# A change to a kernel

A Trainium2 kernel in raw Bass. Each change is traced through the code before it is run; then its result is given, and at the end why.

## The inputs

From the reference program:

~~~python
D_MODEL = 1024
BATCH = 1
SEQ = 128
DEPTH = 2
DEC_BATCH = 1
DEC_SEQ = 256
PAST_LEN = 128
GRID_W = 64
EPS = 1e-6
NEG_INF = -1e30
N_HEADS = 8
N_KV_HEADS = 2
GQA_GROUP = N_HEADS // N_KV_HEADS
HEAD_DIM = 64
ATTN_WIDTH = N_HEADS * HEAD_DIM
KV_WIDTH = N_KV_HEADS * HEAD_DIM
WINDOW = 128
BLOCK = 128
ROPE_THETA = 10000.0
SSD_HEADS = 8
SSD_HEADDIM = 64
SSD_WIDTH = SSD_HEADS * SSD_HEADDIM
SSD_GROUPS = 2
D_STATE = 64
BC_WIDTH = SSD_GROUPS * D_STATE
D_CONV = 5
CHUNK = 128
XBC_WIDTH = SSD_WIDTH + 2 * BC_WIDTH
MIX_WIDTH = ATTN_WIDTH + SSD_WIDTH
IN_WIDTH = ATTN_WIDTH + 2 * KV_WIDTH + XBC_WIDTH + SSD_WIDTH + 2 * SSD_HEADS
N_EXPERTS = 16
N_EXPERT_GROUPS = 4
EXPERTS_PER_GROUP = N_EXPERTS // N_EXPERT_GROUPS
TOP_K = 2
D_FF = 256
kernel_name = 'hybrid_diffusion_ssd_swa_moe_step'
~~~

The reference program's inputs, by name, type and shape:

~~~text
x_prompt: float32 [1, 128, 1024]
x_sample: float32 [1, 256, 1024]
cache_k: float32 [1, 2, 128, 2, 64]
cache_v: float32 [1, 2, 128, 2, 64]
state_ssm: float32 [1, 2, 2, 8, 64, 64]
c: float32 [1, 1024]
c_ctx: float32 [1024]
norm1_w: float32 [2, 1024]
norm2_w: float32 [2, 1024]
final_norm_w: float32 [1024]
w_ada: float32 [2, 1024, 6144]
b_ada: float32 [2, 6144]
w_in: float32 [2, 1024, 2064]
conv_w: float32 [2, 5, 768]
conv_b: float32 [2, 768]
attn_sink: float32 [2, 8]
dt_bias: float32 [2, 2, 8]
a_log: float32 [2, 2, 8]
d_skip: float32 [2, 8]
ssd_norm_w: float32 [2, 512]
w_out: float32 [2, 1024, 1024]
w_router: float32 [1024, 16]
router_bias: float32 [16]
w_gate: float32 [2, 16, 1024, 256]
w_up: float32 [2, 16, 1024, 256]
w_down: float32 [2, 16, 256, 1024]
~~~

## The kernel

This version passes the check below. Parts that the changes do not touch are left out, as marked.

~~~python
import concourse.bass as bass
from concourse import mybir
from contextlib import ExitStack
import numpy as np
P = 128
DM = 1024
KT = DM // P
DEPTH = 2
NT = 3
H = 8
HD = 64
KVH = 2
# ... lines 13 to 16 left out
XM = 6
TAPS = 5
PADW = 392
CONVW = PADW - (TAPS - 1)
# ... lines 21 to 25 left out
SMALL = 18
# ... lines 27 to 33 stand in the diff
def hybrid_step(nc, x_prompt, x_sample, cache_k, cache_v, state_ssm, c, c_ctx, norm1_w, norm2_w,
                final_norm_w, w_ada, b_ada, w_in, conv_w, conv_b, attn_sink, dt_bias, a_log, d_skip,
                ssd_norm_w, w_out, w_router, router_bias, w_gate, w_up, w_down, rope_cos, rope_sin,
# ... lines 37 to 42 left out
    with ctx:
        def sb(name, *shape):
            return ctx.enter_context(nc.sbuf_tensor(name, [P, *shape], fp32))
        def sem(name):
            return ctx.enter_context(nc.semaphore(name))
# ... lines 48 to 50 left out
        mixed = xn
# ... lines 52 to 56 left out
        pT = rot[:, :, 0:NT * P]
# ... lines 58 to 61 left out
        conv = sb("conv", XM, CONVW)
# ... lines 63 to 66 left out
        gm = ssd[:, 0:12 * P].rearrange("p (d t g c) -> p d t g c", d=2, t=NT, g=2)
        init_st, next_st, final_st = (ssd[:, 12 * P + i * 512:12 * P + (i + 1) * 512].rearrange("p (d c) -> p d c", d=2)
                             for i in range(3))
        qT = sb("qT", NT, 4, P)
        kT = sb("kT", 4, P)
        work = sb("work", 4, 512)
# ... lines 73 to 79 left out
        ident = sb("ident", P)
# ... lines 81 to 92 left out
        prm_rows = work[:, 0, 0:P]
# ... lines 94 to 101 stand in the diff
        wdt = sb("wdt", DEPTH, KT, 2 * H)
        vec = sb("vec", DEPTH, 16 + 16 + 8 + 8)
# ... lines 104 to 135 left out
        bank = [ctx.enter_context(nc.psum_tensor(f"bank{i}", [P, 512], fp32)) for i in range(8)]
        landed = [sem(f"landed{i}") for i in range(SLOTS)]
        s_rows, s_x, s_small, s_state = sem("rows_landed"), sem("x_landed"), sem("small_landed"), sem("state_landed")
        s_snw, s_fnw = sem("snw_landed"), sem("fnw_landed")
        s_const = sem("consts_made")
# ... lines 141 to 147 stand in the diff
        s_q, s_kv, s_xbc, s_z = sem("q_mm"), sem("kv_mm"), sem("xbc_mm"), sem("z_mm")
        s_qc, s_kvc, s_xbcc, s_zc, s_dtr = (sem(n) for n in (
            "q_copied", "kv_copied", "xbc_copied", "z_silu", "dt_raw"))
        s_rope, s_qtr, s_qTc, s_conv, s_silu = (sem(n) for n in (
            "rope_done", "q_transposed", "qT_copied", "conv_done", "xbc_silu"))
# ... lines 153 to 160 stand in the diff
        s_sto, s_stoc, s_yoff, s_cdec, s_seg, s_dexp, s_scm, s_y = (sem(n) for n in (
            "state_out_transposed", "state_out_copied", "yoff_mm", "decay_rows", "seg_made", "decay_exp",
            "decay_scores", "y_mm"))
        s_yv, s_yt, s_yp, s_gss, s_grs, s_ssd = (sem(n) for n in (
            "y_skip_made", "yoff_scaled", "y_summed", "gated_sumsq", "gated_rstd", "ssd_done"))
        s_dg, s_gb, s_gbc = sem("diag_made"), sem("gate_mm"), sem("gate_copied")
        s_mt, s_mA, s_mD, s_o, s_oc, s_x1 = (sem(n) for n in (
            "mixed_transposed", "mixT_by_act", "mixT_by_dve", "out_mm", "out_gated", "x_updated"))
        s_r, s_re, s_gate = sem("router_mm"), sem("router_exp"), sem("gates_made")
        s_fin, s_x2 = sem("moe_gated"), sem("moe_added")
        s_iota, s_sel, s_pos, s_posm, s_oh, s_idm, s_idx, s_yidx = (sem(n) for n in (
            "iotas_made", "experts_chosen", "positions_mm", "positions_made", "onehot_made", "ids_mm",
            "slot_tokens_made", "result_rows_made"))
        s_bt, s_btc, s_h = sem("h_transposed_back"), sem("h_rows_copied"), sem("h_rows_stored")
        gathered = [sem(f"gathered{i}") for i in range(4)]
        s_tx, s_xgc, s_gu, s_sil, s_hid, s_th, s_htc, s_dn, s_yc = (sem(n) for n in (
# ... lines 177 to 181 left out
        s_rounds, o_pass, o_step, o_rows, o_add, o_c, o_pos, o_sel, o_c0 = (sem(n) for n in (
            "rounds_counted", "over_passed", "over_step", "over_rows", "over_added", "over_results", "over_positions", "over_column", "over_ids_copied"))
        o_oh, o_idm, o_idx, o_w, o_g, o_tx, o_xgc, o_gu, o_sil, o_hid, o_th, o_htc, o_dn, o_yc, o_yst = (
            sem("over_" + n) for n in ("onehot", "ids_mm", "idx", "weights", "gathered", "xg_transposed",
                                       "xgT_copied", "gate_up_mm", "silu", "hid", "hid_transposed",
                                       "hidT_copied", "down_mm", "y_copied", "y_stored"))
        s_y_out, s_yst, s_out = sem("final_made"), sem("y_stored"), sem("stored")
        def slot(u):
            return ring[:, u % SLOTS, :].rearrange("p (k n) -> p k n", k=KT)
        def bc(v, w):
            return v.unsqueeze(2).broadcast_to([v.shape[0], v.shape[1], w])
        def rep(v, n):
            return v.unsqueeze(1).broadcast_to([v.shape[0], n, v.shape[1]])
        def heads(v, n=H):
            return v.rearrange("p (h c) -> p h c", h=n)
        def tile_at(t):
            return (0, 132, 260)[t]
# ... lines 199 to 207 stand in the diff
            more = eng.value_load(rounds[0:1, l:l + 1], min_val=0, max_val=MORE)
# ... lines 209 to 220 left out
        block = ctx.enter_context(nc.Block())
# ... lines 222 to 237 stand in the diff
                for dst, src in parts:
                    sp.dma_start(dst, src).then_inc(landed[s], 16)
            def columns(u, w):
                v = w.rearrange("(k p) n -> p k n", p=P)
                if u >= SLOTS:
                    sp.wait_ge(*used(u - SLOTS))
                load(u % SLOTS, [(slot(u)[:, 4 * i:4 * i + 4, :], v[:, 4 * i:4 * i + 4, :]) for i in range(2)])
            def expert_unit(l, e, j, s):
# ... lines 246 to 249 left out
                else:
                    load(s, [(ring[:, s, i * 2 * DM:(i + 1) * 2 * DM].rearrange("p (f n) -> p f n", f=2),
# ... lines 252 to 261 stand in the diff
                with sp.Fori(1, E // 4) as i:
                    for s in range(SLOTS):
                        pair, k = divmod(s, 3)
# ... lines 265 to 282 left out
            for t in range(NT):
                sp.wait_ge(s_y_out, t + 1)
                dst = y_prompt[0] if t == 0 else y_sample[0, (t - 1) * P:t * P, :]
                sp.dma_start(dst, xn[:, t, :]).then_inc(s_yst, 16)
            sp.wait_ge(s_yst, 16 * NT)
            sp.wait_ge(s_out, 16 * STORES * DEPTH)
        @block.gpsimd
        def _(pool):
            n = [0]
            def step(ins):
                n[0] += 1
                ins.then_inc(s_pool, 1)
                pool.wait_ge(s_pool, n[0])
# ... lines 296 to 301 stand in the diff
            pool.iota(iota[:, 0:CAP], pattern=[[1, CAP]], base=0, channel_multiplier=0)
# ... lines 303 to 314 left out
            pool.affine_select(out=amask[:, 4, :], in_=amask[:, 4, :], compare_op=ALU.is_ge, fill=NEG, base=0,
                               pattern=[[-1, P]], channel_multiplier=1).then_inc(s_const, 1)
# ... lines 317 to 412 left out
        def _(act):
# ... lines 414 to 418 left out
            for dst, src in (
# ... lines 420 to 426 left out
                dma(dst, src).then_inc(s_rows, 16)
# ... lines 428 to 441 left out
            assert len(small) == SMALL
            for dst, src in small:
                dma(dst, src).then_inc(s_small, 16)
# ... lines 445 to 460 stand in the diff
                    act.wait_ge(s_x, 32)
                for t in range(NT):
                    if k % 2:
                        act.wait_ge(s_x1, 6 * l + 4 + t)
                        act.wait_ge(s_mt, KT * (l + 1))
# ... lines 466 to 471 left out
            def modulated(k):
                l, w = k // 2, k % 2
                act.wait_ge(s_amod, k + 1)
                for kt in range(0, KT, 2):
                    act.wait_ge(s_tr, KT * k + kt + 1)
# ... lines 477 to 481 left out
            def gate_copies(l, w):
                for k in range(4):
                    act.wait_ge(s_gb, 8 * l + 4 * w + k + 1)
                    if w and k == 0:
# ... lines 486 to 493 stand in the diff
                    act.wait_ge(s_q, NT * l + t + 1)
                    act.activation(qkv[:, t, 0:AW].rearrange("p (j a d) -> p a j d", a=2, d=HD),
                                   bank[t][:, :].rearrange("p (a j d) -> p a j d", a=2, d=HD),
                                   ACT.Copy).then_inc(s_qc, 1)
                act.wait_ge(s_zero, l + 1)
                for m in range(XM):
                    act.wait_ge(s_xbc, XM * l + m + 1)
                    b = bank[(6 + m) % 8]
                    act.activation(xpd[:, m, 2:2 + P], b[:, 0:P], ACT.Copy)
                    act.activation(xpd[:, m, 134:390], b[:, P:3 * P], ACT.Copy).then_inc(s_xbcc, 1)
                for t in range(NT):
                    act.wait_ge(s_z, NT * l + t + 1)
                    act.activation(mixed[:, t, 512:1024], bank[4 + t][:, :], ACT.Silu).then_inc(s_zc, 1)
# ... lines 507 to 509 left out
                for m in range(XM):
                    act.wait_ge(s_conv, XM * l + m + 1)
                    act.activation(conv[:, m, :], conv[:, m, :], ACT.Silu).then_inc(s_silu, 1)
# ... lines 513 to 519 stand in the diff
                act.wait_ge(s_dt1, 2 * l + 2)
                act.activation(dtw[:, :, :, :], dtv[:, :, :, :], ACT.Ln).then_inc(s_dt2, 1)
# ... lines 522 to 528 left out
                act.wait_ge(s_attn, NT * (l + 1))
                dma(snw, ssd_norm_w[l].partition_broadcast(P)).then_inc(s_snw, 16)
                for i in range(4):
                    act.wait_ge(s_xtr, 5 * l + i + 1)
                    dst = xs_tok[:, i, :] if i < NT else b_tok[:, :, :].rearrange("p t c -> p (t c)")
                    act.activation(dst, bank[i][:, 0:512 if i < NT else NT * P], ACT.Copy).then_inc(s_xtc, 1)
                act.wait_ge(s_xtr, 5 * l + 5)
                act.activation(init_st[:, :, :].rearrange("p d c -> p (d c)"), bank[4][:, :],
                               ACT.Copy).then_inc(s_stc, 1)
                act.wait_ge(s_cs, l + 1)
                act.activation(ecs[:, :, :, :], cs[:, :, :, :], ACT.Exp)
                act.activation(etot[:, :, :, :], tot[:, :, :, :], ACT.Exp)
                act.activation(wend[:, :, :, :], wend[:, :, :, :], ACT.Exp).then_inc(s_ecs, 1)
                act.wait_ge(s_sto, l + 1)
                act.activation(st_out, bank[2][:, :], ACT.Copy).then_inc(s_stoc, 1)
                act.wait_ge(s_stoc, l + 1)
                for d in range(2):
                    for jj in range(2):
                        dma(new_state[0, l, d].rearrange("(g j hh) p n -> j (hh p) g n", g=2, j=2)[jj],
                            st_out.rearrange("p (d j g n) -> p d j g n", d=2, j=2, g=2)[:, d, jj]
                            ).then_inc(s_out, 16)
# ... lines 550 to 555 stand in the diff
                    act.activation(hT[:, kt, :], bank[kt][:, 0:3 * P], ACT.Copy).then_inc(s_mA, 1)
# ... lines 557 to 561 left out
                for t in range(NT):
                    for hf in range(2):
                        act.wait_ge(s_bt, 6 * l + 2 * t + hf + 1)
                        act.activation(xn[:, t, hf * 512:(hf + 1) * 512], bank[1 + 2 * t + hf][:, :],
                                       ACT.Copy).then_inc(s_btc, 1)
# ... lines 567 to 609 left out
        def _(dve):
            n = [0]
            def step(ins):
                n[0] += 1
                ins.then_inc(s_dve, 1)
                dve.wait_ge(s_dve, n[0])
# ... lines 616 to 624 left out
            dve.tensor_copy(bada[:, :], bank[1][:, 0:96]).then_inc(s_bada, 1)
# ... lines 626 to 647 stand in the diff
                    dve.tensor_scalar(xn[:, t, :], x[:, t, :], rstd[:, k, t:t + 1], None,
                                      ALU.mult).then_inc(s_xn, 1)
            def modulated(k):
                l, w = k // 2, k % 2
                dve.wait_ge(s_amod, k + 1)
                for kt in range(1, KT, 2):
                    dve.wait_ge(s_tr, KT * k + kt + 1)
# ... lines 655 to 658 left out
            def gate_diags(l, w):
                for k in range(4):
# ... lines 661 to 664 left out
                        dve.wait_ge(s_out, 16 * STORES * (l + 1))
# ... lines 666 to 673 stand in the diff
                    dve.wait_ge(s_kv, NT * l + t + 1)
# ... lines 675 to 680 left out
                dve.scalar_tensor_tensor(out=flat(dtu), in0=flat(dtr), scalar=-1.0, in1=flat(dtr),
                                         op0=ALU.mult, op1=ALU.max).then_inc(s_dt1, 1)
                for m in range(XM):
                    dve.wait_ge(s_xbcc, XM * l + m + 1)
# ... lines 685 to 687 left out
                    for k in range(1, TAPS):
                        ins = dve.scalar_tensor_tensor(out=conv[:, m, :], in0=xpd[:, m, k:k + CONVW], scalar=tap(k),
# ... lines 690 to 704 left out
                for d in range(2):
                    ins = dve.tensor_tensor(da[:, d, :, :], dt[:, d, :, :],
# ... lines 707 to 725 left out
                for t in range(NT):
                    nk = P if t == 0 else 3 * P
                    for h in range(H):
# ... lines 729 to 732 left out
                        dve.tensor_copy(pT[:, h % 2, 0:nk], bank[3 + h % 2][:, 0:nk]).then_inc(s_pTc, 1)
# ... lines 734 to 737 left out
                    dve.wait_ge(s_es, NT * l + t + 1)
# ... lines 739 to 754 stand in the diff
                dve.tensor_copy(final_st[:, :, :].rearrange("p d c -> p (d c)"), bank[0][:, :]).then_inc(s_ctxs, 1)
                dve.wait_ge(s_stc, l + 1)
                dve.wait_ge(s_ecs, l + 1)
                for d, t in STATES[2:]:
                    for g in range(2):
                        r = slice(g * HD, (g + 1) * HD)
                        ins = dve.tensor_tensor(heads(next_st[r, d, :], 4), heads(init_st[r, d, :], 4),
# ... lines 762 to 765 left out
                dve.tensor_tensor(nx, nx, bank[1][:, :], ALU.add).then_inc(s_snx, 1)
                def seg(k):
# ... lines 768 to 774 left out
                    dve.tensor_scalar(work[:, k % 2, :], work[:, k % 2, :], 0.0, None, ALU.min).then_inc(s_seg, 1)
                def decayed(k):
# ... lines 777 to 780 left out
                    dve.tensor_tensor(heads(scT[:, k % 3, :], 4), heads(work[:, k % 2, :], 4),
                                      rep(gm[:, d, t, g, :], 4), ALU.mult).then_inc(s_scm, 1)
                def finish(t):
                    v = xs_tok[:, t, :]
# ... lines 785 to 797 stand in the diff
                            step(dve.tensor_tensor(heads(v, 2), heads(v, 2), work[:, 2:4, d * 256:(d + 1) * 256],
                                                   ALU.add))
                    z = mixed[:, t, 512:1024]
                    step(dve.tensor_tensor(z, v, z, ALU.mult))
                    for g in range(2):
                        zg = z[:, g * 256:(g + 1) * 256]
                        ins = dve.tensor_tensor_reduce(out=work[:, 2, g * 256:(g + 1) * 256], in0=zg, in1=zg, scale=1.0,
                                                       scalar=0.0, op0=ALU.mult, op1=ALU.add,
                                                       accum_out=gss[:, t, g:g + 1])
                    ins.then_inc(s_gss, 1)
                    dve.wait_ge(s_grs, NT * l + t + 1)
                    for g in range(2):
                        zg = z[:, g * 256:(g + 1) * 256]
                        ins = dve.scalar_tensor_tensor(out=zg, in0=zg, scalar=grs[:, t, g:g + 1],
                                                       in1=snw[:, g * 256:(g + 1) * 256],
                                                       op0=ALU.mult, op1=ALU.mult)
                    ins.then_inc(s_ssd, 1)
                dve.wait_ge(s_snw, 16 * (l + 1))
                seg(0)
                for k in range(12):
                    if k + 1 < 12:
                        seg(k + 1)
# ... lines 820 to 825 stand in the diff
                    dve.tensor_copy(hT[:, kt, :], bank[kt][:, 0:3 * P]).then_inc(s_mD, 1)
                dve.wait_ge(s_gbc, 8 * l + 4)
                for k in range(6):
                    hf, t = k // 3, k % 3
                    dve.wait_ge(s_o, 6 * l + k + 1)
# ... lines 831 to 990 left out
            dve.wait_ge(s_rstd, 2 * DEPTH + 1)
# ... lines 992 to 996 left out
        def _(pe):
            mm, tr = pe.matmul, pe.transpose
            pe.sem_inc(o_dn, 1)
            def arrived(u):
                pe.wait_ge(landed[u % SLOTS], 32 * (u // SLOTS + 1))
            pe.wait_ge(s_const, 1)
# ... lines 1003 to 1033 stand in the diff
                pe.wait_ge(s_hA, 4 * (k + 1))
                pe.wait_ge(s_hD, 4 * (k + 1))
            def gate_rows(l, w):
                for k in range(4):
# ... lines 1038 to 1041 left out
                    mm(bank[6 + k % 2][:, :], onesP, diag[:, :, :].rearrange("p a c -> p (a c)"),
# ... lines 1043 to 1053 stand in the diff
                for t in range(NT):
                    for kt in range(KT):
                        last = mm(bank[t][:, :], tok(kt, t), slot(u)[:, kt, :], start=kt == 0, stop=kt == KT - 1)
# ... lines 1057 to 1068 left out
                for m in range(XM):
                    v, col = (u + 1, 256 + m * P) if m < 2 else (u + 2, (m - 2) * P)
# ... lines 1071 to 1081 left out
                for t in range(NT):
                    if t < 2:
                        pe.wait_ge(s_kvc, NT * l + t + 2)
                    else:
                        pe.wait_ge(s_xbcc, XM * l + 1)
                    for kt in range(KT):
# ... lines 1088 to 1096 stand in the diff
                        pe.wait_ge(s_qc, NT * l + 1)
# ... lines 1098 to 1108 stand in the diff
                    if 8 * t + h >= 3:
                        pe.wait_ge(s_scc, k - 2)
                    r = slice(HD * (h // 4), HD * (h // 4 + 1))
                    keys = kT[r, 3:4, :] if t == 0 else kT[r, 0:3, :]
                    nk = P if t == 0 else 3 * P
                    mm(bank[(8 * t + h) % 3][:, 0:nk], qT[r, t, h % 4, :], keys.rearrange("p a c -> p (a c)"),
                       start=True, stop=True).then_inc(s_sc, 1)
# ... lines 1116 to 1121 stand in the diff
                    parts = 1 if t == 0 else 3
                    for h in range(H):
# ... lines 1124 to 1127 left out
                        for a in range(parts):
                            last = tr(bank[3 + h % 2][:, a * P:(a + 1) * P], probs[:, h, a * P:(a + 1) * P],
                                      ident[:, :])
# ... lines 1131 to 1142 stand in the diff
                for t in range(NT):
# ... lines 1144 to 1158 left out
                pe.wait_ge(s_da, l + 1)
                pe.wait_ge(s_attn, NT * (l + 1))
                for d in range(2):
# ... lines 1162 to 1174 stand in the diff
                    for g in range(2):
                        r = slice(g * HD, (g + 1) * HD)
                        last = mm(bank[k // 2][r, d * 256:(d + 1) * 256], b_tok[:, t, g * HD:(g + 1) * HD],
# ... lines 1178 to 1181 left out
                for i in range(4):
                    last = tr(bank[2][:, i * P:(i + 1) * P], final_st[:, i // 2, (i % 2) * P:(i % 2 + 1) * P],
                              ident[:, :])
# ... lines 1185 to 1199 stand in the diff
                        pe.wait_ge(s_seg, 12 * l + k - 1)
                    for h in range(4):
                        last = mm(bank[1 + k % 2][:, h * P:(h + 1) * P],
# ... lines 1203 to 1206 left out
                pe.wait_ge(s_snx, l + 1)
# ... lines 1208 to 1211 left out
                for p in range(6):
                    if p < 5:
# ... lines 1214 to 1232 stand in the diff
                    last.then_inc(s_mt, 1)
                pe.wait_ge(s_mA, 4 * (l + 1))
                pe.wait_ge(s_mD, 4 * (l + 1))
                for hf in range(2):
                    arrived(u + hf)
                    for t in range(NT):
                        for kt in range(KT):
# ... lines 1240 to 1246 stand in the diff
                        last = mm(bank[0][:, t * E:(t + 1) * E], tok(kt, t), wr[:, kt, :],
                                  start=kt == 0, stop=kt == KT - 1)
# ... lines 1249 to 1263 left out
                def slot_tokens(b, e, done):
                    for t in range(NT):
                        last = mm(bank[7 if e < 4 else 0][:, 64 + 2 * e:66 + 2 * e], onehot[:, b, t, :], tok_id[:, t, :],
                                  start=t == 0, stop=t == NT - 1)
                    last.then_inc(done, 1)
# ... lines 1269 to 1275 stand in the diff
                                  ident[:, :])
# ... lines 1277 to 1304 left out
                def second_half(e, j, i):
                    pe.wait_ge(s_htc, e + (E * l + 1))
                    pe.wait_ge(s_yc, 2 * e + (2 * E * l + 2))
                    if j % 2 == 0:
                        pe.wait_ge(landed[DN[j]], 32 * i + 32 * (turn + 1))
# ... lines 1310 to 1325 left out
                        second_half(e, j, i)
# ... lines 1327 to 1333 stand in the diff
                    pe.wait_ge(o_g, 16 * q + 16)
# ... lines 1335 to 1347 left out
def rope_tables():
    tokens, grid_w = 256, 64
    row = (np.arange(tokens) // grid_w).astype(np.float32)
    col = (np.arange(tokens) % grid_w).astype(np.float32)
# ... lines 1352 to 1359 left out
def kernel(**inputs):
# ... lines 1361 to 1367 left out
    for name, a in [(n, inputs[n]) for n in _INS] + [("rope_cos", cos), ("rope_sin", sin)]:
        a = _np.ascontiguousarray(a)
        arrays[f"in_{name}_dram"] = a
        args.append(nc.dram_tensor(f"in_{name}_dram", a.shape, _mybir.dt.from_np(a.dtype), kind="ExternalInput").ap())
    for i, shape in enumerate(_OUTS):
        args.append(nc.dram_tensor(f"out_{i}_dram", shape, _mybir.dt.float32, kind="ExternalOutput").ap())
# ... lines 1374 to 1376 left out
~~~

## The check

Each version is built for the chip and then run in the instruction-level simulator with its race detector on. The run must end, and the outputs must be finite and agree with the reference within bounds. A version can fail by a data race, a semaphore race, a deadlock, NaN or inf, wrong values, a read of memory that it has not written, or a refusal by the build. The simulator fills memory that was never written with NaN and refuses most reads of bytes that still belong to an earlier tile. The race detector takes semaphore waits and drains, with what follows from them, as order. Queue order serves between TensorE's matmuls and transposes, except in the row-tile case below; on another engine it does not order a compute instruction's write after an earlier compute instruction's read, whatever the distance. It also counts as data races, when nothing orders them, two engines on one PSUM bank and 32-partition quadrant, reads included; two matmuls from different row tiles of one tiling mode into one bank and quadrant; and two Pool instructions in which different Q7 cores both read or both write the same 16 partitions, the cores being counted from each operand's start partition. A wait on an engine's compute instruction covers its earlier compute instructions. Most reads of SBUF or PSUM bytes last written under another tensor's name are refused, padding included.

## Change 1, to the kernel above

~~~diff
--- before.py
+++ after.py
@@ -27,7 +27,22 @@
 SLOTS = 6
 UNIT = KT * 512
 ADA_U, IN_U, OUT_U, MOE_U = 12, 4, 2, 24
-LAYER_U = ADA_U + IN_U + OUT_U + MOE_U
+ADA_CUT = (4, 18, 24)
+ADA_BLK = 4
+ADA_PART = 14
+C0 = 2 * (ADA_PART - 1)
+ORDER = [("ada", j) for j in range(ADA_CUT[0])]
+IN_AT, OUT_AT, MOE_AT = [], [], []
+for _l in range(DEPTH):
+    IN_AT.append(len(ORDER))
+    ORDER += [("in", IN_U * _l + j) for j in range(IN_U)]
+    ORDER += [("ada", j) for j in range(ADA_CUT[_l], ADA_CUT[_l + 1])]
+    OUT_AT.append(len(ORDER))
+    ORDER += [("out", OUT_U * _l + j) for j in range(OUT_U)]
+    MOE_AT.append(len(ORDER))
+    assert len(ORDER) % SLOTS == 0
+    ORDER += [("moe", MOE_U * _l + j) for j in range(MOE_U)]
+ADA_AT = [ORDER.index(("ada", j)) for j in range(DEPTH * ADA_U)]
 EPS = 1e-6
 NEG = -1e30
 SCALE = HD ** -0.5
@@ -94,8 +109,9 @@
         bada_rows = work[:, 0, P:2 * P]
         prm = sb("prm", P)
         bada = sb("bada", 96)
-        cT = sb("cT", KT, 2)
-        ada_row = work[:, 2:4, :]
+        cpad = sb("cpad", C0 + KT * 2 * ADA_PART)
+        cT = cpad[:, C0:C0 + KT * 2 * ADA_PART].rearrange("p (k w) -> p k w", k=KT)[:, :, 0:2]
+        ada_row = qT[:, 1, :, :].rearrange("p a c -> p (a c)")
         modT = sb("modT", DEPTH, 48, 2)
         amod = sb("amod", 2 * DEPTH, KT, 2)
         wr = sb("wr", KT, E)
@@ -141,7 +157,8 @@
         s_pool, s_dve, s_act = sem("pool_step"), sem("dve_step"), sem("act_step")
         s_zero, s_ctxs, s_bada = sem("borders_zeroed"), sem("ctx_state_copied"), sem("bada_copied")
         s_prmT, s_prm, s_cT, s_a = sem("prm_transposed"), sem("prm_copied"), sem("c_silu"), sem("a_made")
-        s_ada, s_row, s_rowT, s_mod = sem("ada_mm"), sem("ada_row_copied"), sem("ada_transposed"), sem("mod_made")
+        s_ada, s_row, s_rowT, s_mod = (sem(n) for n in (
+            "ada_mm", "ada_rows_copied", "ada_transposed", "mod_made"))
         s_ss, s_rstd, s_xn, s_tr, s_hA, s_hD = (sem(n) for n in (
             "sumsq_made", "rstd_made", "xn_made", "xn_transposed", "hT_by_act", "hT_by_dve"))
         s_amod = sem("amod_made")
@@ -153,8 +170,8 @@
         s_sc, s_scc, s_nm, s_exp, s_es, s_ptr, s_pTc, s_pv, s_attn = (sem(n) for n in (
             "scores_mm", "scores_masked", "max_made", "exp_done", "sink_exp", "probs_transposed",
             "pT_copied", "pv_mm", "attn_done"))
-        s_dt1, s_dt2, s_da, s_cum, s_cs, s_ecs = (sem(n) for n in (
-            "dt_abs", "dt_ln", "da_made", "cumsum_mm", "cs_copied", "decays_made"))
+        s_dt1, s_dt2, s_da, s_cs, s_ecs = (sem(n) for n in (
+            "dt_abs", "dt_ln", "da_made", "cs_copied", "decays_made"))
         s_xtr, s_xtc, s_g, s_gm = sem("xs_transposed"), sem("xs_copied"), sem("g_mm"), sem("g_masked")
         s_xdt, s_xw, s_st, s_stc, s_snx = (sem(n) for n in (
             "xdt_made", "xw_made", "state_mm", "state_copied", "state_next"))
@@ -199,9 +216,14 @@
         def grp(t):
             return min(t, 1)
         STATES = ((0, 0), (1, 0), (0, 1), (1, 2))
-        YOFF_BANK = {(1, 0): 3, (1, 1): 4, (2, 0): 5, (2, 1): 0}
+        YOFF_BANK = (3, 4)
+        Y_BANK = (6, 5, 0)
+        PV_BANK = (5, 6, 5)
+        ADA_BANK = 7
+        g_psum = lambda g: bank[5][:, 96:96 + NT * P] if g else bank[6][:, 0:NT * P]
         STORES = 2 + 4
         onesP = one[:, 0:1].broadcast_to([P, P])
+        F0, F1, F2, F3, F4 = 100, 450, 500, 600, 900
         done_rounds = {}
         def overflow(eng, l, step, start=None, stop=None, end=None):
             eng.wait_ge(s_rounds, l + 1)
@@ -222,16 +244,15 @@
         @block.sync
         def _(sp):
             def used(u):
-                l, j = divmod(u, LAYER_U)
-                if j < ADA_U:
-                    return s_ada, ADA_U * l + j + 1
-                j -= ADA_U
-                if j < IN_U:
+                kind, n = ORDER[u]
+                if kind == "ada":
+                    return s_ada, n + 1
+                if kind == "in":
+                    l, j = divmod(n, IN_U)
                     return ((s_q, NT * (l + 1)), (s_xbc, XM * l + 2), (s_xbc, XM * (l + 1)), (s_z, NT * (l + 1)))[j]
-                j -= IN_U
-                if j < OUT_U:
-                    return s_o, 6 * l + 3 * j + 3
-                j -= OUT_U
+                if kind == "out":
+                    return s_o, 3 * n + 3
+                l, j = divmod(n, MOE_U)
                 pair, k = divmod(j, 3)
                 return (s_gu, E * l + 2 * pair + k + 1) if k < 2 else (s_dn, E * l + 2 * pair + 2)
             def load(s, parts):
@@ -252,10 +273,11 @@
                               w_down[l, e + i].rearrange("(f p) n -> p f n", p=P)) for i in range(2)])
             u = 0
             for l in range(DEPTH):
-                for units, w in ((ADA_U, w_ada), (IN_U, w_in), (OUT_U, w_out)):
-                    for j in range(units):
-                        columns(u, w[l, :, j * 512:(j + 1) * 512])
-                        u += 1
+                while u < MOE_AT[l]:
+                    kind, n = ORDER[u]
+                    w, units = {"ada": (w_ada, ADA_U), "in": (w_in, IN_U), "out": (w_out, OUT_U)}[kind]
+                    columns(u, w[n // units, :, n % units * 512:(n % units + 1) * 512])
+                    u += 1
                 for s in range(SLOTS):
                     sp.wait_ge(*used(u + s - SLOTS))
                     expert_unit(l, 2 * (s // 3), s % 3, s)
@@ -296,6 +318,7 @@
             pool.memset(ident[:, :], 0.0)
             pool.memset(tri[:, :, :], 1.0)
             pool.memset(amask[:, :, :], 0.0)
+            pool.memset(cpad[:, :], 0.0)
             pool.memset(epst[:, 0:NT], -0.5)
             step(pool.memset(one[:, :], 1.0))
             iota = work[:, 3, :].bitcast(i32)
@@ -445,16 +468,15 @@
             act.wait_ge(s_prmT, 1)
             act.activation(prm[:, 0:120], bank[0][:, 0:120], ACT.Copy).then_inc(s_prm, 1)
             act.wait_ge(s_prm, 1)
+            act.wait_ge(s_const, 1)
             act.activation(cT[:, :, :].rearrange("p k g -> p g k"),
                            prm[:, 32:48].rearrange("p (g k) -> p g k", g=2), ACT.Silu).then_inc(s_cT, 1)
             act.wait_ge(s_small, 16 * SMALL)
             act.activation(vec[:, :, 16:32], vec[:, :, 16:32], ACT.Exp).then_inc(s_a, 1)
-            def ada(l):
-                for k in range(ADA_U * l, ADA_U * (l + 1)):
-                    act.wait_ge(s_ada, k + 1)
-                    if k >= 2:
-                        act.wait_ge(s_rowT, k - 1)
-                    act.activation(ada_row[0:2, k % 2, :], bank[6 + k % 2][0:2, :], ACT.Copy).then_inc(s_row, 1)
+            def ada_rows(i):
+                n = 2 * (ADA_CUT[i] - (0, *ADA_CUT)[i])
+                act.wait_ge(s_ada, ADA_CUT[i])
+                act.activation(ada_row[0:n, :], bank[ADA_BANK][0:n, :], ACT.Copy).then_inc(s_row, 1)
             def sumsq(k):
                 l = (k - 1) // 2
                 if k == 0:
@@ -486,8 +508,8 @@
                         act.wait_ge(s_oc, 6 * (l + 1))
                     act.activation(gateB[:, k // 2, (k % 2) * 512:(k % 2 + 1) * 512], bank[6 + k % 2][:, :],
                                    ACT.Copy).then_inc(s_gbc, 1)
+            ada_rows(0)
             for l in range(DEPTH):
-                ada(l)
                 sumsq(2 * l)
                 modulated(2 * l)
                 for t in range(NT):
@@ -513,7 +535,7 @@
                 for i in range(4):
                     act.wait_ge(s_qtr, 4 * l + i + 1)
                     dst = qT[:, i, :, :] if i < 3 else kT[:, :, :]
-                    act.activation(dst.rearrange("p a b -> p (a b)"), bank[(7, 0, 1, 2)[i]][:, :],
+                    act.activation(dst.rearrange("p a b -> p (a b)"), bank[i][:, :],
                                    ACT.Copy).then_inc(s_qTc, 1)
                 act.wait_ge(s_dt1, 2 * l + 1)
                 act.activation(dtu[:, :, :, :], dtu[:, :, :, :], ACT.Exp, scale=-1.0).then_inc(s_dt2, 1)
@@ -550,6 +572,7 @@
                 for k in range(12):
                     act.wait_ge(s_seg, 12 * l + k + 1)
                     act.activation(work[:, k % 2, :], work[:, k % 2, :], ACT.Exp).then_inc(s_dexp, 1)
+                ada_rows(l + 1)
                 gate_copies(l, 0)
                 for kt in range(0, KT, 2):
                     act.wait_ge(s_mt, KT * l + kt + 1)
@@ -626,22 +649,27 @@
             dve.wait_ge(s_bada, 1)
             dve.wait_ge(s_a, 1)
             step(dve.tensor_scalar(vec[:, :, 16:32], vec[:, :, 16:32], -1.0, None, ALU.mult))
-            def ada(l):
-                for j in range(ADA_U):
-                    k = ADA_U * l + j
-                    dve.wait_ge(s_rowT, k + 1)
-                    dve.tensor_tensor(modT[:, l, 4 * j:4 * j + 4, :],
-                                      bank[4 + k % 2][:, 0:8].rearrange("p (j g) -> p j g", g=2),
-                                      bc(bada[:, 48 * l + 4 * j:48 * l + 4 * j + 4], 2), ALU.add
-                                      ).then_inc(s_mod, 1)
-                dve.wait_ge(s_mod, ADA_U * (l + 1))
-                if l == 0:
+            def modulation(i):
+                a, b = (ADA_BLK * v for v in ((0, *ADA_CUT)[i], ADA_CUT[i]))
+                n = (b - a) // ADA_BLK
+                dve.wait_ge(s_rowT, i + 1)
+                mod = modT[:, :, :, :].rearrange("p l b g -> p (l b) g")
+                for blk in range(ADA_BLK):
+                    ins = dve.tensor_tensor(
+                        mod[:, a:b, :].rearrange("p (u k) g -> p u k g", k=ADA_BLK)[:, :, blk, :],
+                        bank[ADA_BANK][:, 2 * n * blk:2 * n * (blk + 1)].rearrange("p (u g) -> p u g", g=2),
+                        bc(bada[:, a:b].rearrange("p (u k) -> p u k", k=ADA_BLK)[:, :, blk], 2), ALU.add)
+                ins.then_inc(s_mod, 1)
+                dve.wait_ge(s_mod, i + 1)
+                if i == 0:
                     dve.wait_ge(s_prm, 1)
-                for w in range(2):
-                    dve.scalar_tensor_tensor(
-                        out=amod[:, 2 * l + w, :, :], in0=modT[:, l, 24 * w + 8:24 * w + 16, :], scalar=1.0,
-                        in1=bc(prm[:, 16 * w + 8 * l:16 * w + 8 * l + 8], 2), op0=ALU.add, op1=ALU.mult
-                    ).then_inc(s_amod, 1)
+                for k in range(2 * DEPTH):
+                    l, w = k // 2, k % 2
+                    if a < 48 * l + 24 * w + 16 <= b:
+                        dve.scalar_tensor_tensor(
+                            out=amod[:, k, :, :], in0=modT[:, l, 24 * w + 8:24 * w + 16, :], scalar=1.0,
+                            in1=bc(prm[:, 16 * w + 8 * l:16 * w + 8 * l + 8], 2), op0=ALU.add, op1=ALU.mult
+                        ).then_inc(s_amod, 1)
             def normed(k):
                 dve.wait_ge(s_rstd, k + 1)
                 for t in range(NT):
@@ -666,8 +694,8 @@
                     col = 16 + 24 * w + 4 * (k % 2)
                     dve.tensor_tensor(diag[:, :, :], rep(ident[:, :], 4),
                                       bc(modT[:, l, col:col + 4, k // 2], P), ALU.mult).then_inc(s_dg, 1)
+            modulation(0)
             for l in range(DEPTH):
-                ada(l)
                 normed(2 * l)
                 modulated(2 * l)
                 for t in range(NT):
@@ -739,16 +767,15 @@
                     step(dve.tensor_tensor(den[:, t, :], rs[:, t, :], es[:, t, :], ALU.add))
                     step(dve.reciprocal(den[:, t, :], den[:, t, :]))
                     dve.wait_ge(s_pv, 24 * l + 8 * (t + 1))
-                    dve.tensor_tensor(heads(mixed[:, t, 0:512]), heads(bank[5 + t][:, :]),
+                    dve.tensor_tensor(heads(mixed[:, t, 0:512]), heads(bank[PV_BANK[t]][:, :]),
                                       bc(den[:, t, :], HD), ALU.mult).then_inc(s_attn, 1)
-                dve.wait_ge(s_cum, l + 1)
+                dve.wait_ge(s_g, l + 1)
                 dve.tensor_copy(flat(cs), bank[5][:, 0:48])
                 step(dve.tensor_copy(flat(tot), bank[5][:, 48:96]))
                 dve.tensor_tensor(wend[:, :, :, :], tot[:, :, :, :], cs[:, :, :, :], ALU.subtract).then_inc(s_cs, 1)
-                dve.wait_ge(s_g, l + 1)
                 for d in range(2):
                     for g in range(2):
-                        ins = dve.tensor_tensor(gm[:, d, :, g, :], heads(bank[6 + g][:, 0:NT * P], NT),
+                        ins = dve.tensor_tensor(gm[:, d, :, g, :], heads(g_psum(g), NT),
                                                 rep(tri[:, d, :], NT), ALU.mult)
                 ins.then_inc(s_gm, 1)
                 dve.wait_ge(s_st, 2 * l + 1)
@@ -785,13 +812,13 @@
                     dve.wait_ge(s_xdt, l + 1)
                     step(dve.tensor_tensor(heads(v), heads(v), bc(vec[:, l, 32:40], HD), ALU.mult))
                     dve.wait_ge(s_y, 6 * l + 2 * t + 2)
-                    step(dve.tensor_tensor(v, v, bank[6 + t % 2][:, :], ALU.add))
+                    step(dve.tensor_tensor(v, v, bank[Y_BANK[t]][:, :], ALU.add))
                     if t:
-                        dve.wait_ge(s_yoff, 4 * (l + 1))
+                        dve.wait_ge(s_yoff, 4 * l + 2 * t)
                         for g in range(2):
                             for d in range(2):
                                 ins = dve.tensor_tensor(heads(work[:, 2 + g, d * 256:(d + 1) * 256], 4),
-                                                        heads(bank[YOFF_BANK[t, g]][:, d * 256:(d + 1) * 256], 4),
+                                                        heads(bank[YOFF_BANK[g]][:, d * 256:(d + 1) * 256], 4),
                                                         bc(ecs[:, d, t, 4 * g:4 * g + 4], HD), ALU.mult)
                         step(ins)
                         for d in range(2):
@@ -820,6 +847,7 @@
                     decayed(k)
                     if k % 4 == 3:
                         finish(k // 4)
+                modulation(l + 1)
                 gate_diags(l, 0)
                 for kt in range(1, KT, 2):
                     dve.wait_ge(s_mt, KT * l + kt + 1)
@@ -1003,31 +1031,36 @@
             pe.wait_ge(s_rows, 16 * 7)
             tr(bank[0][:, 0:120], prm_rows[0:120, :], ident[0:120, 0:120]).then_inc(s_prmT, 1)
             tr(bank[1][:, 0:96], bada_rows[0:96, :], ident[0:96, 0:96]).then_inc(s_prmT, 1)
-            def ada(l, u0):
-                def columns(k):
-                    pe.wait_ge(s_row, k + 1)
-                    if k >= 2:
-                        pe.wait_ge(s_mod, k - 1)
-                    for j in range(4):
-                        last = tr(bank[4 + k % 2][:, 2 * j:2 * j + 2], ada_row[0:2, k % 2, j * P:(j + 1) * P],
-                                  ident[0:2, 0:2])
-                    last.then_inc(s_rowT, 1)
-                for j in range(ADA_U):
-                    k, u = ADA_U * l + j, u0 + j
-                    arrived(u)
-                    if k >= 2:
-                        pe.wait_ge(s_row, k - 1)
-                    for kt in range(KT):
-                        last = mm(bank[6 + k % 2][0:2, :], cT[:, kt, :], slot(u)[:, kt, :],
-                                  start=kt == 0, stop=kt == KT - 1)
-                    last.then_inc(s_ada, 1)
-                    if j:
-                        columns(k - 1)
-                columns(ADA_U * (l + 1) - 1)
+            n_ada = [0]
+            def ada(upto):
+                while n_ada[0] < upto:
+                    j, kt = divmod(n_ada[0], KT)
+                    i = sum(j >= v for v in ADA_CUT)
+                    a, b = (0, *ADA_CUT)[i], ADA_CUT[i]
+                    if kt == 0:
+                        arrived(ADA_AT[j])
+                    c = C0 + kt * 2 * ADA_PART - 2 * (j - a)
+                    last = mm(bank[ADA_BANK][0:2 * (b - a), :], cpad[:, c:c + 2 * (b - a)],
+                              slot(ADA_AT[j])[:, kt, :], start=j == a and kt == 0, stop=j == b - 1 and kt == KT - 1)
+                    n_ada[0] += 1
+                    if kt == KT - 1:
+                        last.then_inc(s_ada, 1)
+            def fill(l, share):
+                a, b = (v * KT for v in ADA_CUT[l:l + 2])
+                ada(a + (b - a) * share // 1000)
+            def ada_columns(i):
+                n = 2 * (ADA_CUT[i] - (0, *ADA_CUT)[i])
+                pe.wait_ge(s_row, i + 1)
+                for blk in range(ADA_BLK):
+                    last = tr(bank[ADA_BANK][:, n * blk:n * (blk + 1)], ada_row[0:n, blk * P:(blk + 1) * P],
+                              ident[0:n, 0:n])
+                last.then_inc(s_rowT, 1)
             def norm_transposes(k):
                 for t in range(NT):
                     pe.wait_ge(s_xn, NT * k + t + 1)
                 for kt in range(KT):
+                    if k == 0 and kt == ADA_BANK:
+                        pe.wait_ge(s_mod, 1)
                     for t in range(NT):
                         last = tr(bank[kt][:, t * P:(t + 1) * P], xn[:, t, kt * P:(kt + 1) * P], ident[:, :])
                     last.then_inc(s_tr, 1)
@@ -1043,11 +1076,10 @@
                        start=True, stop=True).then_inc(s_gb, 1)
             pe.wait_ge(s_cT, 1)
             pe.wait_ge(s_bada, 1)
-            u = 0
+            ada(ADA_CUT[0] * KT)
+            ada_columns(0)
             for l in range(DEPTH):
-                ada(l, u)
-                u += ADA_U
-                pe.wait_ge(s_mod, ADA_U * (l + 1))
+                u = IN_AT[l]
                 norm_transposes(2 * l)
                 tok = lambda kt, t: hT[:, kt, t * P:(t + 1) * P]
                 arrived(u)
@@ -1088,9 +1120,11 @@
                         last = mm(bank[4 + t][:, :], tok(kt, t), slot(u + 3)[:, kt, :],
                                   start=kt == 0, stop=kt == KT - 1)
                     last.then_inc(s_z, 1)
-                u += IN_U
-                for t in range(NT):
-                    pe.wait_ge(s_xbcc, XM * l + t + 2)
+                u = OUT_AT[l]
+                pe.wait_ge(s_xbcc, XM * l + 2)
+                fill(l, 20)
+                for t in range(NT):
+                    pe.wait_ge(s_xbcc, XM * l + t + 3)
                     if t:
                         pe.wait_ge(s_rope, 2 * l + t)
                     else:
@@ -1098,11 +1132,12 @@
                         pe.wait_ge(s_kvc, NT * l + 1)
                     src = qkv[:, 0, 0:512] if t == 0 else rot[:, t - 1, 0:512]
                     for j in range(4):
-                        last = tr(bank[(7, 0, 1)[t]][:, j * P:(j + 1) * P], src[:, j * P:(j + 1) * P], ident[:, :])
+                        last = tr(bank[t][:, j * P:(j + 1) * P], src[:, j * P:(j + 1) * P], ident[:, :])
                     last.then_inc(s_qtr, 1)
-                pe.wait_ge(s_xbcc, XM * l + 5)
+                fill(l, 50)
+                pe.wait_ge(s_xbcc, XM * l + 6)
                 for i, src in enumerate((ckv[:, 0, l, :], rot[:, 0, 512:640], rot[:, 1, 512:640], qkv[:, 0, 512:640])):
-                    last = tr(bank[2][:, i * P:(i + 1) * P], src, ident[:, :])
+                    last = tr(bank[3][:, i * P:(i + 1) * P], src, ident[:, :])
                 last.then_inc(s_qtr, 1)
                 def scores(t, h):
                     k = 24 * l + 8 * t + h
@@ -1116,6 +1151,7 @@
                 pe.wait_ge(s_qTc, 4 * (l + 1))
                 pe.wait_ge(s_zc, NT * (l + 1))
                 pe.wait_ge(s_xbcc, XM * (l + 1))
+                fill(l, 100)
                 for h in range(H):
                     scores(0, h)
                 for t in range(NT):
@@ -1131,12 +1167,15 @@
                         last.then_inc(s_ptr, 1)
                         if t + 1 < NT:
                             scores(t + 1, h)
+                        fill(l, F0 + (F1 - F0) * (8 * t + h + 1) // 24)
                         pe.wait_ge(s_pTc, k + 1)
+                        if t == 2 and h == 0:
+                            pe.wait_ge(s_attn, NT * l + 1)
                         kv = HD * (h // 4)
                         vals = (qkv[:, 0, 640:768],) if t == 0 else (ckv[:, 1, l, :], qkv[:, 1, 640:768],
                                                                      qkv[:, 2, 640:768])
                         for a in range(parts):
-                            last = mm(bank[5 + t][:, h * HD:(h + 1) * HD], pT[:, h % 2, a * P:(a + 1) * P],
+                            last = mm(bank[PV_BANK[t]][:, h * HD:(h + 1) * HD], pT[:, h % 2, a * P:(a + 1) * P],
                                       vals[a][:, kv:kv + HD], start=a == 0, stop=a == parts - 1)
                         last.then_inc(s_pv, 1)
                 pe.wait_ge(s_silu, XM * (l + 1))
@@ -1162,13 +1201,14 @@
                     mm(bank[5][:, 24 * d:24 * d + 24], tri[:, d, :], da[:, d, :, :].rearrange("p t h -> p (t h)"),
                        start=True, stop=True)
                 mm(bank[5][:, 48:96], onesP, da[:, :, :, :].rearrange("p d t h -> p (d t h)"),
-                   start=True, stop=True).then_inc(s_cum, 1)
+                   start=True, stop=True)
                 for i in range(6):
                     t, g = i // 2, i % 2
                     o, r = tile_at(t), slice(g * HD, (g + 1) * HD)
-                    last = mm(bank[6 + g][:, t * P:(t + 1) * P], conv[r, 4, o:o + P],
+                    last = mm(g_psum(g)[:, t * P:(t + 1) * P], conv[r, 4, o:o + P],
                               conv[r, 5, o:o + P], start=True, stop=True)
                 last.then_inc(s_g, 1)
+                fill(l, F2)
                 pe.wait_ge(s_xtc, 4 * (l + 1))
                 for k, (d, t) in enumerate(STATES):
                     pe.wait_ge(s_xw, 4 * l + k + 1)
@@ -1185,15 +1225,17 @@
                 last.then_inc(s_sto, 1)
                 pe.wait_ge(s_stc, l + 1)
                 pe.wait_ge(s_cs, l + 1)
-                for t, d, s in ((1, 0, init_st), (2, 1, init_st), (1, 1, next_st), (2, 0, next_st)):
-                    if s is next_st:
-                        pe.wait_ge(s_snx, l + 1)
+                def from_states(t):
                     o = tile_at(t)
-                    for g in range(2):
-                        r = slice(g * HD, (g + 1) * HD)
-                        last = mm(bank[YOFF_BANK[t, g]][:, d * 256:(d + 1) * 256], conv[r, 5, o:o + P],
-                                  s[r, d, :], start=True, stop=True)
-                    last.then_inc(s_yoff, 1)
+                    for d, s in ((0, init_st), (1, next_st)) if t == 1 else ((1, init_st), (0, next_st)):
+                        for g in range(2):
+                            r = slice(g * HD, (g + 1) * HD)
+                            last = mm(bank[YOFF_BANK[g]][:, d * 256:(d + 1) * 256], conv[r, 5, o:o + P],
+                                      s[r, d, :], start=True, stop=True)
+                        last.then_inc(s_yoff, 1)
+                pe.wait_ge(s_snx, l + 1)
+                from_states(1)
+                fill(l, F3)
                 def decay_rows(k):
                     t, g, d = k // 4, k // 2 % 2, k % 2
                     if k >= 2:
@@ -1214,19 +1256,24 @@
                         decay_rows(2 * p + 2)
                         decay_rows(2 * p + 3)
                     t, g = p // 2, p % 2
-                    if p == 4:
-                        pe.wait_ge(s_gss, NT * l + 1)
+                    if p == 5:
+                        pe.wait_ge(s_gss, NT * l + 2)
+                        from_states(2)
+                    fill(l, F3 + (F4 - F3) * (p + 1) // 6)
                     pe.wait_ge(s_scm, 12 * l + 2 * p + 2)
                     for h in range(4):
                         hh = 4 * g + h
                         for d in range(2):
-                            last = mm(bank[6 + t % 2][:, hh * HD:(hh + 1) * HD],
+                            last = mm(bank[Y_BANK[t]][:, hh * HD:(hh + 1) * HD],
                                       scT[:, (2 * p + d) % 3, h * P:(h + 1) * P],
                                       xdt[:, d, t, hh * HD:(hh + 1) * HD], start=d == 0, stop=d == 1)
                     last.then_inc(s_y, 1)
-                pe.wait_ge(s_ssd, NT * (l + 1))
+                fill(l, 1000)
+                ada_columns(l + 1)
+                pe.wait_ge(s_mod, l + 2)
                 gate_rows(l, 0)
                 pe.wait_ge(s_gbc, 8 * l + 4)
+                pe.wait_ge(s_ssd, NT * (l + 1))
                 for kt in range(KT):
                     for t in range(NT):
                         last = tr(bank[kt][:, t * P:(t + 1) * P], mixed[:, t, kt * P:(kt + 1) * P], ident[:, :])
@@ -1240,7 +1287,6 @@
                             last = mm(bank[3 * hf + t][:, :], tok(kt, t), slot(u + hf)[:, kt, :],
                                       start=kt == 0, stop=kt == KT - 1)
                         last.then_inc(s_o, 1)
-                u += OUT_U
                 norm_transposes(2 * l + 1)
                 for t in range(NT):
                     for kt in range(KT):
@@ -1269,7 +1315,7 @@
                 for e in range(E):
                     pe.wait_ge(s_oh, E * l + e + 1)
                     slot_tokens(e % 4, e, s_idm)
-                turn = u // SLOTS
+                turn = MOE_AT[l] // SLOTS
                 def rows_transposed(buf, done):
                     for kt in range(KT):
                         last = tr(bank[3 + kt // 4][:, kt % 4 * P:(kt % 4 + 1) * P], buf[:, kt * P:(kt + 1) * P],
@@ -1327,7 +1373,6 @@
                 with pe.Fori(0, E // 4 - 1) as i:
                     body(i)
                 body(E // 4 - 1, True)
-                u += MOE_U
                 def again(e, q):
                     pe.wait_ge(o_oh, q + 1)
                     slot_tokens(0, 0, o_idm)
~~~

### Trace

1. Hunks in order.
 - Constants: `LAYER_U` gives way to `ORDER`, `IN_AT`, `OUT_AT`, `MOE_AT`, `ADA_AT`.
 - Buffers: `cT` becomes a view of a zero-padded `cpad`; `ada_row` moves from `work[:, 2:4]` to `qT[:, 1]`.
 - Semaphores: `s_cum` is removed; `s_row`, `s_rowT`, `s_mod` count three parts.
 - Banks: yoff (3, 4), y (6, 5, 0), PV (5, 6, 5), ada 7, G in 6 and 5.
 - Sync: `used` and the load loop follow `ORDER`.
 - Pool: a memset of `cpad`. Act: waits `s_const`; `ada_rows`; q/k transposes read `bank[i]`.
 - DVE: `modulation(i)`, new banks, the `s_yoff` count.
 - PE: `ada`, `fill`, `ada_columns`; new transpose waits; `from_states`; `s_ssd` moved; `u` from tables.

2. Unit order. ada 0..3 are units 0..3, in 4..7, ada 4..17 are 8..21, out 22..23, moe 24..47. Layer 1: in 48..51, ada 18..23 are 52..57, out 58..59, moe from 60. Both 24 and 60 divide by 6, so the assertion holds, and `turn` is 4 and 10. The sync increment over the MoE units is left out; the PE side uses tables only. `used(48-6)` is moe 18, and `used(24-6)` is ada n=14, giving `s_ada >= 15`. For out, `3 * n + 3` with n=2l+j equals the old 6l+3j+3.

3. Can the ring deadlock? Loading unit 8 needs ada 2 used, which is done before layer 0's projections. Loading 10..13 needs in-units 4..7 used, and all those matmuls precede the first fill. Loading 14 needs unit 8 used. PE consumes 8..21 and then 22 in the load order. No cycle.

4. Padded columns. C0=26 and the width is 26+224=250. Part 1: `c = 26 + 28*kt - 2*m`, window 28. At kt=0, m=13, c=0; at kt=7, m=0, the end is 26+196+28=250, in bounds. The live pair sits at window position 2m; the neighbouring kt pairs sit at 2m+28 and 2m-28, both outside. So each unit adds only to rows 2m and 2m+1, and zeros elsewhere. Parts 0 and 2 (8 and 12 wide) are narrower.

5. Who writes the padding? `pool.memset(cpad[:, :], 0.0)` comes before the `s_const` increment, and Act now waits `s_const` before its Silu into `cT`. PE waits `s_cT` before the first ada. Closed, with the same tensor name throughout.

6. One long accumulation in bank 7: start at j==a, kt==0 and stop at the last. The Trainium skill's PSUM page says a first_mm matmul clears bits only in its own bank and quadrants, so starts in other banks are harmless. Does anyone else touch bank 7 while it is open? xbc m=1 used it; `s_xbcc, XM * l + 2` precedes `fill(l, 20)`. z uses 4, 5, 6. q/k transposes use 0..3, scores 0..2, probs transposes 3, 4, PV 5, 6, 5, states 0, 1, decay rows 1, 2, y 6, 5, 0. The dt matmuls' bank is in left-out lines; nothing printed puts it in 7.

7. q/k transposes. xbc m sits in bank (6+m)%8: m=2,3,4,5 are banks 0,1,2,3. The new waits are t+3 for banks 0..2 and +6 for bank 3, so each covers its copy. Act reads `bank[i]`. Scores then wait for four `s_qTc`, and probs transposes reuse bank 3 after that.

8. PV. Bank 5 at t=2 overwrites t=0's results. PE waits `s_attn, NT * l + 1` at t=2, h=0 before the PV matmul. Could that hang? DVE's attn for t=0 needs `s_es` 1 and `s_pv` 8, already issued; DVE reaches it before the t=2 probs. Closed. Banks 5 and 6 were emptied of z by `s_zc`.

9. Cumsum and G. Bank 5 holds columns 0..95 and G for g=1 at 96..479, inside 512. All are single-shot matmuls, so later starts cost nothing. Row tiles: g=0 (rows 0..63) goes only to bank 6, g=1 (rows 64..127) only to bank 5; the cumsums contract all 128 rows and are another tiling mode. DVE now waits `s_g` before reading `cs`, so it never reads bank 5 while PE writes it. The wait covers the cumsums as earlier instructions. The only printed wait on `s_cum` is gone with it.

10. yoff. `from_states(1)` follows `s_stc` and `s_snx`; banks 3 and 4 were last read by Act's `s_xtc` and `s_stc` copies. Each bank sees one row tile. The increment sits inside the (d, s) loop, two per t, so `4 * l + 2 * t` is right for t=1 and t=2. The order for t=2 is d=1 from init, d=0 from next, as before.

11. Reuse for t=2: PE at p=5 waits `s_gss, NT * l + 2`, made in finish(1) after the stepped reads of banks 3 and 4. Is there a cycle? finish(1) follows decayed(7), which follows seg(8); decay rows 8 and 9 are issued at p=3. It needs `s_y` 6l+4, the p=3 increment, and `s_yoff` 4l+2. All precede p=5. The producer of `s_grs` is not printed; DVE needs it only after that `s_gss` increment.

12. y banks. Bank 6 after G0 and bank 5 after G1 are ordered by `s_scm`, since DVE's masking is earlier. Bank 0 at p=4 had states, read by DVE before `s_snx`. The former p==4 wait is unnecessary because t=2 no longer writes t=0's bank.

13. Act `ada_rows(l+1)` writes `qT[:, 1]` rows 0..27 after `s_ada` 18 or 24; that PE increment comes after every score matmul's read of qT. The transposes read it after `s_row`, and Act's next copy of the q transposes into qT waits for a later `s_qtr`. The tensor name stays qT. Left-out aliases of qT cannot be checked.

14. `ada_columns`: 4 transposes of [n,128] into columns n*blk, n=8, 28, 12, at most 112 columns. Bank 7 is rewritten only after Act's read. `modulation` takes [P, units, 2] at `2*n*blk`, its n being units, which agrees; the bias is at unit*4+blk. Parts cover blocks 0..16, 16..72, 72..96.

15. Are modulations ready in time? amod thresholds are 16, 40, 64, 88: k=0 in part 0, k=1 and k=2 in part 1, k=3 in part 2. The counts stay in order for `s_amod >= k+1`. Gate 0 of layer 0 (16..24) is in part 1, made just before `gate_diags(0, 0)`; layer 1's first gate (64..72) is in part 1 too; its second (88..96) is in part 2.

16. Removed waits. Layer 0: transposes into bank 7 wait `s_mod` 1; banks 0 and 1 are released through `s_cT` (after `s_prm`) and `s_bada`. Layer 1: the transposes wait `s_xn`, which follows DVE's MoE work, and `s_rstd` after Act's sumsq, itself after Act's MoE reads. Some links of that chain are left out. The first scratch writes over the parameter rows come after `s_ada` 4, later on PE than both row transposes.

17. Tail: `gate_rows` writes banks 6 and 7 after `s_mod` l+2; DVE's modulation comes after finish(2), so bank 6 is read by then. `s_ssd` and `s_gbc` both precede the mixed transposes over all eight banks. Act reaches `ada_rows` after its twelve exps, so PE is not starved.

18. Weighing. `cpad` adds 936 bytes, small. No fault is found on the printed lines. The riskiest new access is `from_states(2)` overwriting banks 3 and 4, closed by `pe.wait_ge(s_gss, NT * l + 2)`; next is the long accumulation in bank 7, closed by keeping every other user out while it is open, with `s_xbcc, XM * l + 2` before `fill(l, 20)` for xbc m=1. The residual risk lies in unprinted aliases of qT and the dt bank. The forecast is a pass.

Verdict before the run: it passes the check (chance of passing: 82 in 100).

### Result

The version passed the check.

## Why change 1 passed

A near version failed with a data race:

~~~text
PsumBankConflict: PSUM bank conflict (core 0): PE WRITE(bank3) and the earlier Activation READ(bank3) both use PSUM bank 3, partitions 0-31, and nothing orders them: the earlier instruction is Activation instruction #56 and engine PE is only synchronized with Activation instructions through #48.
Prior Instruction I-1084 : ACT Activation out=[dt.float32@xpad_set+2094:[[3072, 128], [1, 256]]] in=[dt.float32@bank3_set+128:[[512, 128], [1, 256]], 0, 1, 0] func=ActivationFunctionType.Copy  update:S[xbc_copied]++1
[cut]
~~~

From that version to this one (the hunks that bear on the fault; 11 others are left out):

~~~diff
--- before.py
+++ after.py
@@ -524,5 +536,5 @@
                     act.wait_ge(s_qtr, 4 * l + i + 1)
                     dst = qT[:, i, :, :] if i < 3 else kT[:, :, :]
-                    act.activation(dst.rearrange("p a b -> p (a b)"), bank[(3, 0, 1, 2)[i]][:, :],
+                    act.activation(dst.rearrange("p a b -> p (a b)"), bank[i][:, :],
                                    ACT.Copy).then_inc(s_qTc, 1)
                 act.wait_ge(s_dt1, 2 * l + 1)
@@ -1096,7 +1123,8 @@
                 u = OUT_AT[l]
                 pe.wait_ge(s_xbcc, XM * l + 2)
-                for t in range(NT):
+                fill(l, 20)
+                for t in range(NT):
+                    pe.wait_ge(s_xbcc, XM * l + t + 3)
                     if t:
-                        pe.wait_ge(s_xbcc, XM * l + t + 2)
                         pe.wait_ge(s_rope, 2 * l + t)
                     else:
@@ -1105,10 +1133,10 @@
                     src = qkv[:, 0, 0:512] if t == 0 else rot[:, t - 1, 0:512]
                     for j in range(4):
-                        last = tr(bank[(3, 0, 1)[t]][:, j * P:(j + 1) * P], src[:, j * P:(j + 1) * P], ident[:, :])
+                        last = tr(bank[t][:, j * P:(j + 1) * P], src[:, j * P:(j + 1) * P], ident[:, :])
                     last.then_inc(s_qtr, 1)
                 fill(l, 50)
-                pe.wait_ge(s_xbcc, XM * l + 5)
+                pe.wait_ge(s_xbcc, XM * l + 6)
                 for i, src in enumerate((ckv[:, 0, l, :], rot[:, 0, 512:640], rot[:, 1, 512:640], qkv[:, 0, 512:640])):
-                    last = tr(bank[2][:, i * P:(i + 1) * P], src, ident[:, :])
+                    last = tr(bank[3][:, i * P:(i + 1) * P], src, ident[:, :])
                 last.then_inc(s_qtr, 1)
                 def scores(t, h):
~~~

The easiest place to break is the reuse of the banks that held the xbc products. Product m sits in `bank[(6 + m) % 8]`, so m=2, 3, 4, 5 fill banks 0, 1, 2, 3, and Act empties each with two copies, the second incrementing `s_xbcc`. Now q/k transpose t goes to `bank[t]` behind `pe.wait_ge(s_xbcc, XM * l + t + 3)`, which is exactly the copy of m=t+2. The fourth goes to `bank[3]` behind `XM * l + 6`, the copy of m=5.

The near version sent t=0 to bank 3 through `bank[(3, 0, 1)[t]]` after only `XM * l + 2`. Its message shows Act reading bank3 from offset 128 into xpad at 2094 = 5·392 + 134, which is the second copy of m=5. PE knew Act only through #48. The two copies each of m=2, 3, 4 and 5 are the 8 instructions #49 to #56, so #48 is the second copy of m=1, the one that `XM * l + 2` waits for. The printed part of the message does not name the PE instruction, but among the printed PE lines only the t=0 transposes write bank 3 with no more than that count waited for.

The deciding rule is the message's and the check's: two engines on one PSUM bank and 32-partition quadrant need an order. The Trainium skill's PSUM page gives the same hazard for the chip. In the kernel before the change, t=0 used bank 7, the bank of m=1, so `t + 2` was enough there.

The trace in hindsight. The forecast was right. Step 7 decided it: it maps m=2 to 5 onto banks 0 to 3 and matches t+3 and +6 to their copies, which is the gap the near version failed on. Recounted: width 250, windows 8, 28 and 12, amod thresholds 16, 40, 64, 88, G columns 96..479, and 936 added bytes all hold. Step 11's absence of a cycle also holds with decay row 11, whose wait needs seg(9), after finish(1): finish(1) needs nothing of PE later than the p=3 products. Steps 6 and 13 left the dt bank and aliases of `qT` open, and step 16 a partly unprinted chain; the pass settles these for the simulator only. Steps 6, 13 and 16 rested partly on left-out lines.

To carry over. When a change renumbers the PSUM banks of a transpose or matmul, list for each bank its last reader and the semaphore count of that read, and check that the writer waits for that count, not the count that suited the old bank.
